# A change to a kernel

A Trainium2 kernel in Tile for eight cores. Each change is traced through the code before it is run; then its result is given, and at the end why.

## The inputs

From the reference program:

~~~python
D_MODEL = 1024
BATCH = 1
SEQ = 512
DEPTH = 2
N_EVEN = (DEPTH + 1) // 2
N_ODD = DEPTH // 2
GRID_W = 64
CONV_DIM = 512
CONV_WIDTH = 31
SSM_DIM = 512
SSM_GROUP = 16
SSM_GROUPS = SSM_DIM // SSM_GROUP
SSM_STATE = 64
MIX_DIM = CONV_DIM + SSM_DIM
AB_IN_DIM = 2 * CONV_DIM + SSM_DIM
NA_HEADS = 16
NA_HEAD_DIM = D_MODEL // NA_HEADS
NA_WIN_ROWS = 8
NA_WIN_COLS = 16
FFN_DIM = -(-(8 * D_MODEL) // (3 * 256)) * 256
NORM_EPS = 1e-6
LN_EPS = 1e-5
MASK_VALUE = -1e30
kernel_name = 'hybrid_conv_s5_natten_encoder'
~~~

The reference program's inputs, by name, type and shape, before any split over the cores:

~~~text
x: bfloat16 [1, 512, 1024]
mix_norm: bfloat16 [2, 1024]
ffn_norm: bfloat16 [2, 1024]
ffn_w_gate: bfloat16 [2, 1024, 2816]
ffn_w_up: bfloat16 [2, 1024, 2816]
ffn_w_down: bfloat16 [2, 2816, 1024]
ab_w_in: bfloat16 [1, 1024, 1536]
conv_w: bfloat16 [1, 31, 512]
conv_b: bfloat16 [1, 512]
conv_ln_g: bfloat16 [1, 512]
conv_ln_b: bfloat16 [1, 512]
ssm_lambda_re: bfloat16 [1, 2, 32, 64]
ssm_lambda_im: bfloat16 [1, 2, 32, 64]
ssm_log_step: bfloat16 [1, 2, 32]
ssm_b_re: bfloat16 [1, 2, 32, 64, 16]
ssm_b_im: bfloat16 [1, 2, 32, 64, 16]
ssm_c_re: bfloat16 [1, 2, 32, 16, 64]
ssm_c_im: bfloat16 [1, 2, 32, 16, 64]
ssm_d: bfloat16 [1, 512]
ssm_glu_w: bfloat16 [1, 512, 512]
ssm_glu_b: bfloat16 [1, 512]
ab_w_out: bfloat16 [1, 1024, 1024]
na_w_qkv: bfloat16 [1, 1024, 3072]
na_q_norm: bfloat16 [1, 64]
na_k_norm: bfloat16 [1, 64]
na_rpb: bfloat16 [1, 16, 15, 31]
na_w_out: bfloat16 [1, 1024, 1024]
~~~

## The kernel

This version passes the check below. Parts that the changes do not touch are left out, as marked.

~~~python
import ml_dtypes
import numpy as np
import concourse.bass as bass
import concourse.tile as tile
from concourse import mybir
BF = mybir.dt.bfloat16
HF = mybir.dt.float16
F32 = mybir.dt.float32
ACT = mybir.ActivationFunctionType
ALU = mybir.AluOpType
AX = mybir.AxisListType
GROUPS = [list(range(8))]
ALL = ("core_a", "core_b", "hbm")
NA, NR = 36, 64
C_M8, C_I8, C_ROT = 8 * NA, 8 * NA + 8, 8 * NA + 16
C_TH = C_ROT + 16 * NR
PADW = 80
MAGIC = 12582912.0
def input_shard_spec():
    return {
        "ffn_w_gate": (None, None, ALL),
        "ffn_w_up": (None, None, ALL),
        "ffn_w_down": (None, ALL, None),
        "conv_w": (None, None, ALL),
        "conv_b": (None, ALL),
        "ssm_lambda_re": (None, None, ALL, None),
        "ssm_lambda_im": (None, None, ALL, None),
        "ssm_log_step": (None, None, ALL),
        "ssm_b_re": (None, None, ALL, None, None),
        "ssm_b_im": (None, None, ALL, None, None),
        "ssm_c_re": (None, None, ALL, None, None),
        "ssm_c_im": (None, None, ALL, None, None),
        "ssm_d": (None, ALL),
        "na_rpb": (None, ALL, None, None),
    }
def _consts():
    ci = np.zeros((128, 192), np.float32)
    ci[:, 64:192] = np.eye(128)
    ci[np.arange(128), np.arange(128) % 64] = 1.0
    cb = np.zeros((128, 640 + 128), np.float32)
    q = np.arange(128)
    c16 = (q // 64) * 8 + q % 8
    def m(cols_q, kc):
        st = np.clip(cols_q - 8, 0, 48)
        ok = (kc[None, :] >= st[:, None]) & (kc[None, :] < st[:, None] + 16)
        return np.where(ok, 0.0, -1e30)
    def order(lo, n):
        return np.concatenate([np.tile(lo + 8 * i + np.arange(8), 8) for i in range(n // 8)])
    cb[:, 0:192] = m(c16, np.concatenate([order(0, 8), order(8, 16)]))
    cb[:, 192:448] = m(16 + c16, np.concatenate([order(8, 16), order(24, 16)]))
    cb[:, 448:640] = m(48 + c16, np.concatenate([order(40, 16), order(56, 8)]))
    pp = (7 - (q % 64) // 8) * 16 + 15 - c16
    cb[pp, 640 + q] = 1.0
    cb[pp, 0:640] = cb[q, 0:640].copy()
    ce = np.zeros((10, C_TH + 256), np.float32)
    e = ce[0:8, 0:8 * NA].reshape(8, 8, NA)
    rot = ce[:, C_ROT:C_TH].reshape(10, 2, 8, NR)
    for gd in range(8):
        bwd = gd >= 4
        pc, pe, k = np.arange(9), np.arange(8), np.arange(NR)
        e[gd, gd, 0:9] = e[gd, gd, 9:18] = (8 - pc) if bwd else pc
        e[gd, gd, 18:26] = e[gd, gd, 26:34] = pe if bwd else 7 - pe
        e[gd, gd, 34:36] = 1
        rot[gd, :, gd] = (NR - 1 - k) if bwd else k
        ce[gd, C_M8 + gd] = 8
        ce[gd, C_I8 + gd] = 1
    for h in range(2):
        o = ce[8 + h, 0:8 * NA].reshape(8, NA)
        o[:, 0:9] = 0.25 + h / 4
        o[:, 9:18] = 0.5 + h / 4
        o[:, 18:26] = 0.25 - h / 4
        o[:, 26:34] = 0.5 - h / 4
        o[:, 34] = 0.25
        rot[8 + h, 0] = 0.25
        ce[8 + h, C_TH:].reshape(2, 128)[:, 64 * h:64 * h + 64] = 1.0
    return ci, cb, ce
def kernel(tc, ins, outs):
    nc = tc.nc
    V, S, P, T = nc.vector, nc.scalar, nc.gpsimd, nc.tensor
    dma = nc.sync.dma_start
    ci_np, cb_np, ce_np = _consts()
    ce_d = nc.inline_tensor(ce_np, name="cec")
    ci_d = nc.inline_tensor(ci_np.astype(ml_dtypes.bfloat16), name="cic")
    cb_d = nc.inline_tensor(cb_np.astype(ml_dtypes.bfloat16), name="cbc")
    import contextlib
    with contextlib.ExitStack() as stack:
# ... lines 87 to 89 left out
        def tl(shape, dt, name, tag=None, bufs=None):
            if tag is None:
                return cur[0].tile(list(shape), dt, name=name)
            return (cur[0] if tag in ("part0", "part1", "rc0", "rc1", "act", "th", "ph", "rnd", "outaT", "outbT") else sb).tile(list(shape), dt, name=name, tag=tag, bufs=bufs)
        def ps(shape=(128, 512), dt=F32, name="pb"):
            return psp.tile(list(shape), dt, name=name, tag="bank")
        def mm(out, lhsT, rhs, start, stop):
            return T.matmul(out, lhsT, rhs, start=start, stop=stop)
        pid = nc.sync.partition_id()
        ENG = mybir.EngineType
        gate_info = mybir.DependencyInfo(mybir.DependencyClass.Sync, mybir.DependencyReason.DATA)
        def gated(inst, after):
            tc.add_manual_dep(inst.ins, after.ins.name, gate_info, reason="gate")
        ci = tl((128, 192), BF, "ci")
        cb = tl((128, 768), BF, "cb")
        VT = tl((128, 96), F32, "VT")
        ones = tl((128, 128), BF, "ones")
        identh = tl((128, 128), HF, "identh")
        bones = tl((128, 128), BF, "bones")
        eps = tl((128, 3), F32, "eps")
        bn = tl((128, 2, 8, 32), BF, "bn")
        wqkv = tl((128, 8, 3, 128), BF, "wqkv")
        wno = tl((128, 8, 1024), BF, "wno")
        wg = [tl((128, 8, 352), BF, f"wg{l}") for l in range(2)]
        wu = [tl((128, 8, 352), BF, f"wu{l}") for l in range(2)]
        wd = [tl((128, 3, 1024), BF, f"wd{l}") for l in range(2)]
        ident, id64 = ci[:, 64:192], ci[:, 0:64]
        x0 = tl((128, 8, 64), F32, "x0", tag="xres", bufs=3)
        def load_ffn(l, after=None):
            g, u, d = wg[l], wu[l], wd[l]
            def put(o, i):
                inst = dma(o, i)
                if after is not None:
                    gated(inst, after)
            for t_, nm in ((g, "ffn_w_gate"), (u, "ffn_w_up")):
                for q in range(2):
                    put(t_[:, 4 * q:4 * q + 4], ins[nm][l].rearrange("(k p) n -> p k n", p=128)[:, 4 * q:4 * q + 4])
            put(d[:, 0:2], ins["ffn_w_down"][l, 0:256].rearrange("(k p) n -> p k n", p=128))
            put(d[0:96, 2], ins["ffn_w_down"][l, 256:352])
        LNEXP, SILU = "natural_log_exp_and_others", "silu_and_others"
        chain = {"act": None}
        def table(name):
            if chain["act"] is None:
                return S.preload_act_table_set(name)
            with tc.issue_after(chain["act"].ins):
                return S.preload_act_table_set(name)
        def rms_gather(xT, gcol, nm, kmajor=False):
# ... lines 137 to 139 left out
            for q in hs:
                S.activation(sq[:, q], xT[:, q], ACT.Square)
                V.tensor_tensor(xg[:, q], xT[:, q],
                                VT[:, gcol + q.start:gcol + q.stop].unsqueeze(2).to_broadcast([128, 4, 64]), ALU.mult)
            pss = ps((128, 64))
            for k in range(8):
                mm(pss[:], ones[:], sq[:, k, :], k == 0, k == 7)
            warm(8)
            rs = tl((128, 64), F32, "rs" + nm, tag="rs", bufs=1)
            pre = table(LNEXP)
            with tc.issue_after(pre.ins):
                S.activation(rs[:], pss[:], ACT.Ln, bias=eps[:, 0:1], scale=1.0 / 1024)
            chain["act"] = S.activation(rs[:], rs[:], ACT.Exp, scale=-0.5)
            hT = [tl((128, 4, 64), HF, f"hT{i}{nm}", tag=f"hT{i}", bufs=1) for i in range(2)]
            hA = [tl((128, 4, 8, 64) if kmajor else (128, 8, 4, 64), HF, f"hA{i}{nm}", tag=f"hA{i}", bufs=2) for i in range(2)]
            pat = "R p k t -> S p k R t" if kmajor else "R p k t -> S p R k t"
            for i, q in enumerate(hs):
                chain["hT"] = V.tensor_tensor(hT[i][:], xg[:, q], rs[:].unsqueeze(1).to_broadcast([128, 4, 64]), ALU.mult)
            with tc.collective(replica_groups=GROUPS, shared_outs=[t[:] for t in hA], sems=2) as cc:
                for i in range(2):
                    cc.remote_dma_broadcast_einops(hA[i][:], hT[i][:], remote_sem=cc.sems[i], repeat=pat)
                for i in range(2):
                    cc.wait_inc(cc.sems[i], 16, acquire=[hA[i][:]])
            if kmajor:
                return lambda k: hA[k // 4][:, k % 4]
            return lambda k: hA[k // 4][:, :, k % 4, :]
        def a2a2(outs_, ins_, pattern):
            with tc.collective(replica_groups=GROUPS, shared_outs=[t[:] for t in outs_], sems=2) as cc:
                for i in range(2):
                    cc.remote_dma_broadcast_einops(outs_[i][:], ins_[i][:], remote_sem=cc.sems[i], rearrange=pattern)
                for i in range(2):
                    cc.wait_inc(cc.sems[i], 16, acquire=[outs_[i][:]])
        def warm(n):
            junk = ps((128, 512))
            for _ in range(n):
                mm(junk[:], ident, wsrc[0], True, True)
        def a2a(out, in_, pattern):
            with tc.collective(replica_groups=GROUPS, shared_outs=[out], sems=1) as cc:
                (recv,) = cc.sems
                cc.remote_dma_broadcast_einops(out, in_, remote_sem=recv, rearrange=pattern)
                cc.wait_inc(recv, 16, acquire=[out])
# ... lines 181 to 191 left out
        lst = tl((8, 1), BF, "lst")
        lraw = tl((8, 2, 64), BF, "lraw")
        ce = tl((10, C_TH + 256), F32, "ce")
        craw = tl((128, 2, 64), BF, "craw")
        braw = tl((64, 2, 8, 16), BF, "braw")
        win = tl((128, 8, 5, 64), BF, "win")
        adma(lst[:], ins["ssm_log_step"][0].rearrange("d g -> (d g)").unsqueeze(1))
        adma(lraw[:, 0, :], ins["ssm_lambda_re"][0].rearrange("d g n -> (d g) n"))
        adma(lraw[:, 1, :], ins["ssm_lambda_im"][0].rearrange("d g n -> (d g) n"))
        adma(ci[:], ci_d[:, :])
        adma(ce[:], ce_d[:, :])
        S.preload_act_table_set(LNEXP)
        pdma = nc.gpsimd.dma_start
# ... lines 205 to 214 left out
        for i, nm in enumerate(("ssm_b_re", "ssm_b_im")):
            dma(braw[:, i], ins[nm][0].rearrange("d g n c -> n (d g) c"))
        dma(vec2[0:15, :], ins["conv_w"][0, 0:30].rearrange("(m two) c -> m (two c)", two=2))
        dma(vec2[15:16, 0:64], ins["conv_w"][0, 30:31])
        dma(vec2[32:40, 0:64], ins["conv_ln_g"][0].rearrange("(r c) -> r c", c=64))
# ... lines 220 to 229 left out
        SG = tl((64, 4, 240), BF, "SG")
        P.memset(SG[:], 0.0)
        JJ = tl((128, 8, 112), BF, "JJ")
        P.memset(JJ[:], 0.0)
        apad = tl((128, 544), HF, "apad")
        P.memset(apad[:], 0.0)
        V.memset(ones[:], 1.0)
        wz = sb.tile([128, 512], BF, name="wz")
        V.memset(wz[:], 0.0)
        wsrc = [wz[:]]
        V.memset(eps[:, 0:1], 1e-6)
        V.memset(eps[:, 1:2], 1e-5)
        V.memset(eps[:, 2:3], MAGIC)
        V.memset(bones[:], 0.0)
        V.memset(bones[0:64, 0:64], 1.0)
        V.memset(bones[64:128, 64:128], 1.0)
        PR = tl((8, 3, 128), F32, "PR")
        t8 = tl((8, 2, 128), F32, "t8")
        dup = lambda a: a.unsqueeze(1).to_broadcast([8, 2, 64])
        two = lambda a: a.rearrange("p (h n) -> p h n", h=2)
        th1, th8 = ce[0:8, C_TH:C_TH + 128], ce[0:8, C_TH + 128:C_TH + 256]
        dt8 = tl((8, 1), F32, "dt8")
        S.activation(dt8[:], lst[:], ACT.Exp)
        V.tensor_scalar(two(t8[:, 0]), dup(lraw[:, 1, :]), dt8[:], 0.15915494309189535, ALU.mult, ALU.mult)
        V.tensor_scalar(t8[:, 1], t8[:, 0], MAGIC, MAGIC, ALU.add, ALU.subtract)
        V.tensor_tensor(th1, t8[:, 0], t8[:, 1], ALU.subtract)
        V.tensor_scalar(two(PR[:, 0]), dup(lraw[:, 0, :]), dt8[:], None, ALU.mult)
        V.tensor_scalar(t8[:, 0], th1, 8.0, None, ALU.mult)
        V.tensor_scalar(t8[:, 1], t8[:, 0], MAGIC, MAGIC, ALU.add, ALU.subtract)
        V.tensor_tensor(th8, t8[:, 0], t8[:, 1], ALU.subtract)
        for i in range(2):
            V.tensor_copy(two(PR[:, 1 + i]), dup(lraw[:, i, :]))
        pt = ps((128, 96), BF)
        T.transpose(pt[:, 0:16], vec1[:], ci[0:16, 64:80])
        V.tensor_copy(VT[:, 0:16], pt[:, 0:16])
        px = ps((128, 8, 64), BF)
        for k in range(8):
            T.transpose(px[:, k, :], xs[:, 128 * k:128 * k + 128], ci[0:64, 64:128])
        sq0 = tl((128, 8, 64), BF, "sq0", tag="sq", bufs=1)
        xg0 = tl((128, 8, 64), F32, "xg0", tag="xg", bufs=1)
        halves = [slice(0, 4), slice(4, 8)]
        for q in halves:
            S.activation(sq0[:, q], px[:, q], ACT.Square)
        for q in halves:
            V.tensor_tensor(xg0[:, q], px[:, q], VT[:, q].unsqueeze(2).to_broadcast([128, 4, 64]), ALU.mult)
        pss = ps((128, 64))
        for k in range(8):
            mm(pss[:], ones[:], sq0[:, k, :], k == 0, k == 7)
        rs0 = tl((128, 64), F32, "rs0", tag="rs", bufs=1)
        S.activation(rs0[:], pss[:], ACT.Ln, bias=eps[:, 0:1], scale=1.0 / 1024)
        S.activation(rs0[:], rs0[:], ACT.Exp, scale=-0.5)
        hT0 = [tl((128, 4, 64), HF, f"hT{i}0", tag=f"hT{i}", bufs=1) for i in range(2)]
        hA0 = [tl((128, 8, 4, 64), HF, f"hA{i}0", tag=f"hA{i}", bufs=2) for i in range(2)]
        for i, q in enumerate(halves):
            last = V.tensor_tensor(hT0[i][:], xg0[:, q], rs0[:].unsqueeze(1).to_broadcast([128, 4, 64]), ALU.mult)
        for hf in range(2):
            P.tensor_copy(win[:, :, 3 - 2 * hf, :], win[:, :, 2 - 2 * hf, :])
        with tc.collective(replica_groups=GROUPS, shared_outs=[t[:] for t in hA0], sems=2) as cc:
            for i in range(2):
                cc.remote_dma_broadcast_einops(hA0[i][:], hT0[i][:], remote_sem=cc.sems[i], repeat="R p k t -> S p R k t")
            for i in range(2):
                cc.wait_inc(cc.sems[i], 16, acquire=[hA0[i][:]])
        h0 = lambda k: hA0[k // 4][:, :, k % 4, :].rearrange("p s (r c) -> p r s c", c=8)
        glw = tl((128, 8, 512), BF, "glw")
        gated(dma(glw[64:128], ins["ssm_glu_w"][0].rearrange("(r p) n -> p r n", p=64)), last)
# ... lines 295 to 297 left out
                dma(wout[64 * hf:64 * hf + 64, 4 * q:4 * q + 4],
                    ins["ab_w_out"][0][512 * hf + 256 * q:512 * hf + 256 * q + 256].rearrange("(r p) n -> p r n", p=64))
        load_ffn(0)
        wq_v = ins["na_w_qkv"][0].rearrange("(k p) n -> p k n", p=128)
        for i in range(3):
            dma(wqkv[:, :, i, :], wq_v[:, :, bass.ds(pid * 128 + 1024 * i, 128)])
        dma(cb[:], cb_d[:, :])
        dma(rp[:, 24:55], ins["na_rpb"][0].rearrange("h r c -> (h r) c"))
        rpd = nc.dram_tensor("rpb_pad", [30, PADW], BF, kind="Internal")
        dma(rpd[:, :], rp[:])
        V.tensor_copy(SG[:, :, 112:128], ci[0:64, 0:64].rearrange("p (g c) -> p g c", g=4))
        pmg, pph = ps((128, 8, NA)), ps((128, 8, NA))
        mm(pmg[:], PR[:, 0, :], ce[0:8, 0:8 * NA], True, True)
        mm(pph[:], ce[:, C_TH:C_TH + 128], ce[:, 0:8 * NA], True, True)
        pq = ps((128, 3, 8))
        mm(pq[:, 0], PR[:, 0, :], ce[0:8, C_M8:C_I8], True, True)
        for i in range(2):
            mm(pq[:, 1 + i], PR[:, 1 + i, :], ce[0:8, C_I8:C_ROT], True, True)
        prot = [ps((128, 8, NR)) for _ in range(2)]
        for i in range(2):
            mm(prot[i][:], ce[:, C_TH + 128:C_TH + 256], ce[:, C_ROT + 512 * i:C_ROT + 512 * i + 512], True, True)
        pb = ps((128, 2, 8, 16))
        mm(pb[:], ci[0:64, 0:128], braw[:], True, True)
        pc = ps((128, 2, 8, 16))
        for i in range(2):
            for hf in range(2):
                mm(pc[64 * hf:64 * hf + 64, i], craw[:, i, :], ident, True, True)
        mg = tl((128, 8, NA), F32, "mg")
        S.activation(mg[:], pmg[:], ACT.Exp)
        m8 = tl((128, 8, 1), F32, "m8")
        S.activation(m8[:, :, 0], pq[:, 0], ACT.Exp)
        S.preload_act_table_set(SILU)
        rn = tl((128, 8, NA), F32, "rn")
        V.tensor_scalar(rn[:], pph[:], MAGIC, MAGIC, ALU.add, ALU.subtract)
        V.tensor_tensor(rn[:], pph[:], rn[:], ALU.subtract)
        sn = tl((128, 8, NA), F32, "sn")
        S.activation(sn[:], rn[:], ACT.Sin, scale=6.2831845)
        L2 = tl((128, 2, 8), F32, "L2")
        V.tensor_copy(L2[:], pq[:, 1:3])
        den = tl((128, 3, 8), F32, "den")
        V.tensor_tensor(den[:, 0:2], L2[:], L2[:], ALU.mult)
        V.tensor_tensor(den[:, 2], den[:, 0], den[:, 1], ALU.add)
        V.reciprocal(den[:, 2], den[:, 2])
        V.tensor_tensor(L2[:], L2[:], den[:, 2:3].to_broadcast([128, 2, 8]), ALU.mult)
        V.tensor_copy(identh[:], ident)
        dec = tl((128, 8, NR), F32, "dec")
        V.tensor_copy(dec[:], m8[:].to_broadcast([128, 8, NR]))
        V.memset(dec[:, 0:4, 0:1], 0.0)
        V.memset(dec[:, 4:8, NR - 1:NR], 0.0)
        ab = tl((128, 8, NA), F32, "ab")
        V.tensor_tensor(ab[:], sn[:], mg[:], ALU.mult)
        wide = {}
        for nm, lo, n in (("ga", 18, 8), ("de", 26, 8), ("al", 0, 9), ("be", 9, 9)):
            wide[nm] = tl((128, 8, n, 16), HF, "w" + nm)
            S.activation(wide[nm][:], ab[:, :, lo:lo + n].unsqueeze(3).to_broadcast([128, 8, n, 16]), ACT.Copy)
        co = tl((128, 8), F32, "co")
        V.tensor_scalar(co[:], ab[:, :, 34], -1.0, None, ALU.add)
        mA = tl((128, 2, 8), F32, "mA")
        mB = tl((128, 2, 8), F32, "mB")
        V.tensor_tensor(mA[:], L2[:], co[:].unsqueeze(1).to_broadcast([128, 2, 8]), ALU.mult)
        V.tensor_tensor(mB[:], L2[:, ::-1], ab[:, :, 35].unsqueeze(1).to_broadcast([128, 2, 8]), ALU.mult)
        cc1 = tl((128, 8), F32, "cc1")
        ci2 = tl((128, 2, 8), F32, "ci2")
        V.tensor_tensor(cc1[:], mA[:, 0], mB[:, 0], ALU.add)
        V.tensor_tensor(ci2[:, 0], mA[:, 1], mB[:, 1], ALU.subtract)
        V.tensor_tensor(ci2[:, 1], mB[:, 1], mA[:, 1], ALU.subtract)
        bt = tl((128, 2, 8, 16), F32, "bt")
        bu = tl((128, 2, 8, 16), F32, "bu")
        V.tensor_tensor(bt[:], pb[:], cc1[:].unsqueeze(1).unsqueeze(3).to_broadcast([128, 2, 8, 16]), ALU.mult)
        V.tensor_tensor(bu[:], pb[:, ::-1], ci2[:].unsqueeze(3).to_broadcast([128, 2, 8, 16]), ALU.mult)
        bc = tl((128, 2, 8, 16), HF, "bc")
        V.tensor_tensor(bc[:], bt[:], bu[:], ALU.add)
        def outer(eng, name, c0, c1, mats, op, nj):
            o = tl((128, 8, nj, 16), HF, name)
            t1 = tl((128, 8, nj, 16), HF, name + "a")
            bm = lambda a: a.unsqueeze(2).to_broadcast([128, 8, nj, 16])
            eng.tensor_tensor(t1[:], wide[c0][:], bm(mats[:, 0]), ALU.mult)
            eng.tensor_tensor(o[:], wide[c1][:], bm(mats[:, 1]), ALU.mult)
            eng.tensor_tensor(o[:], t1[:], o[:], op)
            return o
        Et = outer(V, "Et", "ga", "de", bc, ALU.add, 8)
        ct = tl((128, 2, 8, 16), HF, "ct")
        V.tensor_copy(ct[:], pc[:])
        bst = tl((128, 8, 16), HF, "bst")
        V.tensor_copy(bst[0:64], bc[0:64, 0])
        V.tensor_copy(bst[64:128], bc[64:128, 1])
        def zmm(p, i0, n, kh):
            for k in range(4 * kh, 4 * kh + 4):
                mm(p[:], win[:, k, i0:i0 + n, :].rearrange("p a b -> p (a b)"), h0(k), k == 0, k == 7)
        pu, pzg, pza = ps((64, 512)), ps((128, 512)), ps((128, 512))
        zmm(pu, 4, 1, 0)
        zmm(pzg, 2, 2, 0)
        zmm(pza, 0, 2, 0)
        T.transpose(pt[:, 32:96], vec2[:], ci[0:64, 64:128])
        T.transpose(pt[:, 16:32], vec3[:], ci[0:16, 64:80])
        pe = ps((128, 8, 128), HF)
        for g in range(8):
            T.transpose(pe[:, g, :], Et[:, g].rearrange("p j c -> p (j c)"), identh[:])
        E1 = tl((128, 8, 128), HF, "E1")
        E2 = tl((128, 8, 128), HF, "E2")
        rr = [tl((128, 8, NR), F32, f"rr{i}") for i in range(2)]
        rf = [tl((128, 8, NR), F32, f"rf{i}") for i in range(2)]
        tab = [tl((128, 8, NR), HF, f"tab{i}") for i in range(2)]
        for i in range(2):
            S.activation(rr[i][:], prot[i][:], ACT.Identity, bias=eps[:, 2:3])
            V.scalar_tensor_tensor(rf[i][:].rearrange("p g k -> p (g k)"), rr[i][:].rearrange("p g k -> p (g k)"), MAGIC,
                                   prot[i][:].rearrange("p g k -> p (g k)"), ALU.subtract, ALU.subtract)
        S.activation(E1[:], pe[:], ACT.Copy)
        ctab, stab = tab
        V.tensor_copy(VT[:, 16:96], pt[:, 16:96])
        idh = tl((128, 64), BF, "idh")
        V.tensor_scalar(idh[:], id64, 0.5, None, ALU.mult)
        dg = tl((128, 16, 64), BF, "dg")
        P.tensor_tensor(dg[:], idh[:].unsqueeze(1).to_broadcast([128, 16, 64]),
                        VT[:, 32:48].unsqueeze(2).to_broadcast([128, 16, 64]), ALU.mult)
        G1 = outer(V, "G1", "al", "be", ct, ALU.add, 9)
        dgd = tl((16, 4, 16), BF, "dgd")
        V.tensor_tensor(dgd[:], ci[0:16, 0:16].unsqueeze(1).to_broadcast([16, 4, 16]),
                        VT[0:16, 82:86].unsqueeze(2).to_broadcast([16, 4, 16]), ALU.mult)
        V.tensor_copy(E2[:, :, 0:64], pe[:, :, 64:128])
        V.tensor_scalar(E2[:, :, 64:128], pe[:, :, 0:64], -1.0, None, ALU.mult)
        G2 = outer(P, "G2", "be", "al", ct, ALU.subtract, 9)
        zmm(pu, 4, 1, 1)
        uT = tl((64, 64, 8), HF, "uT")
        S.activation(uT[:].rearrange("p k j -> p (k j)"), pu[:], ACT.Copy)
        zmm(pzg, 2, 2, 1)
        tz = tl((128, 512), HF, "tz")
        S.activation(tz[:], pzg[:], ACT.Tanh, scale=0.5)
        for i in range(2):
            S.activation(tab[i][:], rf[i][:], ACT.Sin, scale=-6.2831845)
        pU = ps((128, 4, 64))
        for g in range(4):
            for j in range(8):
                mm(pU[:, g, :], SG[:, g, 112 - 16 * j:240 - 16 * j], uT[:, :, j], j == 0, j == 7)
        U = tl((128, 4, 64), HF, "U")
        S.activation(U[:], pU[:], ACT.Copy)
        zmm(pza, 0, 2, 1)
        for hf in range(2):
            sl = slice(64 * hf, 64 * hf + 64)
            V.scalar_tensor_tensor(apad[sl, 15 - hf:527 - hf], tz[sl], 1.0, pza[sl], ALU.add, ALU.mult)
        pX = [ps((128, 8, 64)) for _ in range(2)]
        for E_, p in zip((E1, E2), pX):
            for gd in range(8):
                mm(p[:, gd, :], E_[:, gd, :], U[:, gd % 4, :], True, True)
        Kb = tl((16, 4, 15, 16), HF, "Kb")
        for q in range(2):
            pk = ps((16, 2, 15, 16))
            for gg in range(2):
                g = 2 * q + gg
                o = lambda a, b: pk[:, gg, a:b, :].rearrange("p l c -> p (l c)")
                r = lambda gd, a, b: G1[:, gd, a:b, :].rearrange("p l c -> p (l c)")
                mm(o(0, 8), bst[:, 4 + g, :], r(4 + g, 1, 9), True, False)
                mm(o(7, 8), bst[:, g, :], r(g, 0, 1), False, False)
                mm(o(7, 8), ci[0:16, 0:16], dgd[:, g, :], False, True)
                mm(o(8, 15), bst[:, g, :], r(g, 1, 8), True, True)
            S.activation(Kb[:, 2 * q:2 * q + 2], pk[:], ACT.Copy)
        m1 = tl((128, 8, 64), F32, "m1")
        m2 = tl((128, 8, 64), F32, "m2")
        V.tensor_tensor(m1[:], pX[0][:], ctab[:], ALU.mult)
        V.tensor_tensor(m2[:], pX[1][:], stab[:], ALU.mult)
        V.tensor_tensor(m1[:], m1[:], m2[:], ALU.add)
        W = tl((128, 8, 64), HF, "W")
        f = lambda t, a: t[:, 4 * a:4 * a + 4].rearrange("p g k -> p (g k)")
        V.tensor_tensor_scan(f(W, 0), f(dec, 0), f(m1, 0), 0.0, ALU.mult, ALU.add)
        V.tensor_tensor_scan(f(W, 1)[:, ::-1], f(dec, 1)[:, ::-1], f(m1, 1)[:, ::-1], 0.0, ALU.mult, ALU.add)
        P1 = tl((128, 8, 64), HF, "P1")
        P2 = tl((128, 8, 64), HF, "P2")
# ... lines 465 to 467 left out
        gdel = tl((8, 8, 64), BF, "gdel")
        V.tensor_scalar(gdel[:], ci[0:8, 0:8].unsqueeze(2).to_broadcast([8, 8, 64]), 0.5, None, ALU.mult)
        V.tensor_copy(x0[:], px[:])
        AY = tl((128, 512), HF, "AY")
        AR = tl((128, 8, 64), HF, "AR")
        tord = lambda a: a.rearrange("p (r s c) -> p s r c", r=8, s=8)
        sord = lambda a: a.rearrange("p (s r c) -> p s r c", r=8, s=8)
        pcv = ps((64, 512))
        for m in range(16):
            mm(pcv[:], dg[:, m, :], apad[:, 2 * m:2 * m + 512], m == 0, m == 15)
        ayc = S.activation(sord(AY[0:64]), tord(pcv[:]), ACT.Identity, bias=VT[0:64, 86:87])
        S.preload_act_table(ACT.Gelu_apprx_tanh)
        a2a(AR[0:64], AY[0:64].rearrange("p (s t) -> p s t", s=8), "R p S t -> S p R t")
        for q in range(4):
            ld = dma(wno[:, 2 * q:2 * q + 2], ins["na_w_out"][0].rearrange("(k p) n -> p k n", p=128)[:, 2 * q:2 * q + 2])
            if q == 0:
                gated(ld, ayc)
        pT = ps((128, 4, 128))
        for g in range(4):
            for j in range(8):
                mm(pT[:, g, :], SG[0:16, 0, 112 - 16 * j:240 - 16 * j],
                   Kb[:, g, 7 - j:15 - j, :].rearrange("p l c -> p (l c)"), j == 0, j == 7)
        TT = tl((128, 4, 128), HF, "TT")
        S.activation(TT[:], pT[:], ACT.Copy)
        pY = ps((128, 4, 64))
        for g in range(4):
            mm(pY[:, g, :], TT[:, g, :], U[:, g, :], True, False)
            fl = lambda t, gd, a: t[:, gd, a:a + 8, :].rearrange("p j c -> p (j c)")
            mm(pY[:, g, 1:64], fl(G1, g, 1), P1[:, g, 0:63], False, False)
            mm(pY[:, g, 1:64], fl(G2, g, 1), P2[:, g, 0:63], False, False)
            mm(pY[:, g, 0:63], fl(G1, 4 + g, 0), P1[:, 4 + g, 1:64], False, False)
            mm(pY[:, g, 0:63], fl(G2, 4 + g, 0), P2[:, 4 + g, 1:64], False, True)
        Yg = tl((128, 4, 64), HF, "Yg")
        S.activation(Yg[:], pY[:], ACT.Gelu_apprx_tanh)
        S.preload_act_table_set(LNEXP)
        warm(3)
        pm = ps((64, 64))
        for r in range(8):
            mm(pm[:], ones[0:64, 0:64], AR[0:64, r, :], r == 0, r == 7)
        mean = tl((64, 64), F32, "mean")
        V.tensor_scalar(mean[:], pm[:], 1.0 / 512, None, ALU.mult)
        xc = tl((64, 8, 64), F32, "xc")
        V.tensor_tensor(xc[:], AR[0:64], mean[:].unsqueeze(1).to_broadcast([64, 8, 64]), ALU.subtract)
        pyt = ps((128, 64, 8))
        for j in range(8):
            for g in range(4):
                mm(pyt[64:128, :, j], JJ[:, j, 48 - 16 * g:112 - 16 * g], Yg[:, g, :], g == 0, g == 3)
        last = V.tensor_copy(sord(AY[64:128]), tord(pyt[64:128].rearrange("p k j -> p (k j)")))
        a2a(AR[64:128], AY[64:128].rearrange("p (s t) -> p s t", s=8), "R p S t -> S p R t")
        warm(3)
        sqc = tl((64, 8, 64), BF, "sqc")
        S.activation(sqc[:], xc[:], ACT.Square)
        bt64 = lambda c: VT[0:64, c:c + 8].unsqueeze(2).to_broadcast([64, 8, 64])
        V.tensor_tensor(xc[:], xc[:], bt64(64), ALU.mult)
        pv = ps((64, 64))
        for r in range(8):
            mm(pv[:], ones[0:64, 0:64], sqc[:, r, :], r == 0, r == 7)
        pg = ps((128, 8, 64))
        mm(pg[64:128], glb[:], gdel[:], True, False)
        warm(3)
        rsv = tl((64, 64), F32, "rsv")
        S.activation(rsv[:], pv[:], ACT.Ln, bias=eps[0:64, 1:2], scale=1.0 / 512)
        S.activation(rsv[:], rsv[:], ACT.Exp, scale=-0.5)
        S.preload_act_table_set(SILU)
        V.tensor_tensor(xc[:], xc[:], rsv[:].unsqueeze(1).to_broadcast([64, 8, 64]), ALU.mult)
        mix = tl((128, 8, 64), HF, "mix")
        V.tensor_tensor(xc[:], xc[:], bt64(72), ALU.add)
        S.activation(mix[0:64], xc[:], ACT.Silu)
        for ro in range(8):
            for r in range(8):
                mm(pg[64:128, ro, :], glw[64:128, r, 64 * ro:64 * ro + 64], AR[64:128, r, :], False, ro == 7 and r == 7)
        warm(3)
        tg = tl((128, 8, 64), HF, "tg")
        chain["act"] = S.activation(tg[64:128], pg[64:128], ACT.Tanh)
        V.scalar_tensor_tensor(mix[64:128], tg[64:128], 1.0, AR[64:128], ALU.add, ALU.mult)
        def proj_res(w, src, x, nm):
            xn = tl((128, 8, 64), F32, "x" + nm, tag="xres", bufs=3)
            for dh in range(2):
                p = ps((128, 4, 64))
                for d in range(4 * dh, 4 * dh + 4):
                    for r in range(8):
                        mm(p[:, d - 4 * dh, :], w[:, r, 128 * d:128 * d + 128], src[:, r, :], r == 0, r == 7)
                q = slice(4 * dh, 4 * dh + 4)
                V.tensor_tensor(xn[:, q], p[:], x[:, q], ALU.add)
            return xn
        x1 = proj_res(wout, mix, x0, "1")
        region.__exit__(None, None, None)
        FT = ((0, 128), (128, 128), (256, 96))
# ... lines 556 to 578 left out
        def evac(i, out, p):
            if i % 2 == 0:
                S.activation(out, p, ACT.Copy)
            else:
                V.tensor_copy(out, p)
        def ffn(l, x, nm):
# ... lines 585 to 596 left out
            for dh in range(2):
                q = slice(4 * dh, 4 * dh + 4)
                p = ps((128, 4, 64))
                for r in range(8):
                    mm(p[:], ident, rc[dh][:, r], r == 0, r == 7)
                V.tensor_tensor(xn[:, q], p[:], x[:, q], ALU.add)
            return xn
        cur[0] = sb
# ... lines 605 to 607 left out
        BM = tl((128, 2, 640), BF, "BM")
        for h in range(2):
            for o, lo, n, kc in ((0, 0, 64, 8), (64, 64, 128, 16), (192, 0, 128, 0), (320, 128, 128, 16),
                                 (448, 0, 128, 0), (576, 128, 64, 16)):
                c = n // 8
                P.tensor_tensor(BM[:, h, o:o + n].rearrange("p (r j c) -> p r j c", j=8, c=8),
                                bn[:, h, :, kc:kc + c].rearrange("p j (r c) -> p r j c", c=8),
                                cb[:, o:o + n].rearrange("p (r j c) -> p r j c", j=8, c=8), ALU.add)
        qkg = tl((128, 2), F32, "qkg")
        V.tensor_scalar(qkg[:, 0:1], VT[:, 80:81], 0.125, None, ALU.mult)
        V.tensor_copy(qkg[:, 1:2], VT[:, 81:82])
        qz = tl((128, 2, 8, 64), HF, "qz")
        P.memset(qz[64:128, 0], 0.0)
        P.memset(qz[0:64, 1], 0.0)
        hk = rms_gather(x2, 8, "1", kmajor=True)
        with tc.manual_schedule(engines={ENG.PE, ENG.Activation}):
            pqk = [ps((128, 512)) for _ in range(2)]
# ... lines 625 to 628 left out
            VB = ((0, 1), (1, 2), (3, 2), (5, 2), (7, 1))
# ... lines 630 to 632 left out
            def vproj(i):
                c0, cn = VB[i]
                p = pv_[0:64 * cn, i] if i < 4 else pv5[0:64 * cn]
                for k in range(8):
                    mm(p, hk(k)[:, c0:c0 + cn, :].rearrange("p r t -> p (r t)"), wqkv[:, k, 2, :], k == 0, k == 7)
# ... lines 638 to 643 left out
            pn = [ps((128, 512)) for _ in range(2)]
            mm(pn[0][:], bones[:], sqs[0][:], True, True)
            vproj(1)
            mm(pn[1][:], bones[:], sqs[1][:], True, True)
            for i in range(2, 5):
                vproj(i)
            for i in range(2):
                sd = tl((128, 512), F32, f"qsd{i}")
                S.activation(sd[:], pn[i][:], ACT.Ln, bias=eps[:, 0:1], scale=1.0 / 64)
                chain["act"] = S.activation(sd[:], sd[:], ACT.Exp, scale=-0.5)
                if i == 0:
                    V.scalar_tensor_tensor(kn[:], pqk[1][:], qkg[:, 1:2], sd[:], ALU.mult, ALU.mult)
                else:
                    for h in range(2):
                        hs = slice(64 * h, 64 * h + 64)
# ... lines 659 to 664 left out
            OT = tl((128, 8, 64), HF, "OT")
            st = {}
            def scores(b):
# ... lines 668 to 671 left out
                for h in range(2):
                    mm(p[:, h, 0:tw], cb[:, 640:768], BM[:, h, bo:bo + tw], True, False)
                    mm(p[:, h, 0:tw], qz[:, h, 2 * b:2 * b + 2, :].rearrange("p r t -> p (r t)"),
                       kn[:, 64 * VB[b][0]:64 * VB[b][0] + tw], False, True)
                nm = tl((128, 2), F32, f"nm{b}")
                V.tensor_reduce(nm[:], p[:, :, 0:tw], axis=AX.X, op=ALU.max, negate=True)
                pr = tl((128, 2, 256), BF, f"pr{b}")
                sm = tl((128, 2), F32, f"sm{b}")
# ... lines 680 to 685 left out
            def trans(b):
                wid, pr = st[b]
                ptp = ps((128, 2, 2, 128), BF)
                pts = tl((128, 2, 2, 128), BF, f"pts{b}")
                for i in range(2):
                    for h in range(2):
                        w0 = (0, wid[0])[i]
                        T.transpose(ptp[0:wid[i], i, h, :], pr[:, h, w0:w0 + wid[i]], ident)
                for i in range(2):
                    evac(i, pts[0:wid[i], i], ptp[0:wid[i], i])
                st[b] = (wid, pts)
            def av(b):
                wid, pts = st[b]
                pO = ps((128, 2, 128))
                for h in range(2):
                    for i in range(2):
                        mm(pO[:, h], vt[b + i][:], pts[0:wid[i], i, h, :], i == 0, i == 1)
                for h in range(2):
                    hs = slice(64 * h, 64 * h + 64)
                    evac(h, OT[hs, 2 * b:2 * b + 2, :].rearrange("p r t -> p (r t)"), pO[hs, h])
# ... lines 706 to 717 left out
        OR = tl((128, 8, 64), HF, "OR")
# ... lines 719 to 723 left out
        XR = tl((128, 8, 64), HF, "XR")
# ... lines 725 to 759 left out
~~~

## The check

Each version is built for the chip and then run in the instruction-level simulator with its race detector on. The run must end, and the outputs must be finite and agree with the reference within bounds. A version can fail by a data race, a semaphore race, a deadlock, NaN or inf, wrong values, a read of memory that it has not written, or a refusal by the build. The simulator fills memory that was never written with NaN and refuses most reads of bytes that still belong to an earlier tile. Tile gives a tile its slot at its first write; tiles of one tag take their slots in the order in which the code first writes them, while other ready work may be reordered; a deadlock over slots is found when the kernel is built.

## Change 1, to the kernel above

~~~diff
--- before.py
+++ after.py
@@ -12,8 +12,8 @@
 GROUPS = [list(range(8))]
 ALL = ("core_a", "core_b", "hbm")
 NA, NR = 36, 64
-C_M8, C_I8, C_ROT = 8 * NA, 8 * NA + 8, 8 * NA + 16
-C_TH = C_ROT + 16 * NR
+C_ROT = 8 * NA
+C_TH = C_ROT + 8 * NR
 PADW = 80
 MAGIC = 12582912.0
 def input_shard_spec():
@@ -54,16 +54,14 @@
     cb[pp, 0:640] = cb[q, 0:640].copy()
     ce = np.zeros((10, C_TH + 256), np.float32)
     e = ce[0:8, 0:8 * NA].reshape(8, 8, NA)
-    rot = ce[:, C_ROT:C_TH].reshape(10, 2, 8, NR)
+    rot = ce[:, C_ROT:C_TH].reshape(10, 8, NR)
     for gd in range(8):
         bwd = gd >= 4
         pc, pe, k = np.arange(9), np.arange(8), np.arange(NR)
         e[gd, gd, 0:9] = e[gd, gd, 9:18] = (8 - pc) if bwd else pc
         e[gd, gd, 18:26] = e[gd, gd, 26:34] = pe if bwd else 7 - pe
         e[gd, gd, 34:36] = 1
-        rot[gd, :, gd] = (NR - 1 - k) if bwd else k
-        ce[gd, C_M8 + gd] = 8
-        ce[gd, C_I8 + gd] = 1
+        rot[gd, gd] = (NR - 1 - k) if bwd else k
     for h in range(2):
         o = ce[8 + h, 0:8 * NA].reshape(8, NA)
         o[:, 0:9] = 0.25 + h / 4
@@ -71,7 +69,6 @@
         o[:, 18:26] = 0.25 - h / 4
         o[:, 26:34] = 0.5 - h / 4
         o[:, 34] = 0.25
-        rot[8 + h, 0] = 0.25
         ce[8 + h, C_TH:].reshape(2, 128)[:, 64 * h:64 * h + 64] = 1.0
     return ci, cb, ce
 def kernel(tc, ins, outs):
@@ -106,7 +103,7 @@
         ones = tl((128, 128), BF, "ones")
         identh = tl((128, 128), HF, "identh")
         bones = tl((128, 128), BF, "bones")
-        eps = tl((128, 3), F32, "eps")
+        eps = tl((128, 4), F32, "eps")
         bn = tl((128, 2, 8, 32), BF, "bn")
         wqkv = tl((128, 8, 3, 128), BF, "wqkv")
         wno = tl((128, 8, 1024), BF, "wno")
@@ -240,10 +237,12 @@
         V.memset(eps[:, 0:1], 1e-6)
         V.memset(eps[:, 1:2], 1e-5)
         V.memset(eps[:, 2:3], MAGIC)
+        V.memset(eps[:, 3:4], 1.5707963)
         V.memset(bones[:], 0.0)
         V.memset(bones[0:64, 0:64], 1.0)
         V.memset(bones[64:128, 64:128], 1.0)
-        PR = tl((8, 3, 128), F32, "PR")
+        PR = tl((8, 128), F32, "PR")
+        lrl = tl((8, 2, 128), BF, "lrl")
         t8 = tl((8, 2, 128), F32, "t8")
         dup = lambda a: a.unsqueeze(1).to_broadcast([8, 2, 64])
         two = lambda a: a.rearrange("p (h n) -> p h n", h=2)
@@ -253,12 +252,12 @@
         V.tensor_scalar(two(t8[:, 0]), dup(lraw[:, 1, :]), dt8[:], 0.15915494309189535, ALU.mult, ALU.mult)
         V.tensor_scalar(t8[:, 1], t8[:, 0], MAGIC, MAGIC, ALU.add, ALU.subtract)
         V.tensor_tensor(th1, t8[:, 0], t8[:, 1], ALU.subtract)
-        V.tensor_scalar(two(PR[:, 0]), dup(lraw[:, 0, :]), dt8[:], None, ALU.mult)
+        V.tensor_scalar(two(PR[:]), dup(lraw[:, 0, :]), dt8[:], None, ALU.mult)
         V.tensor_scalar(t8[:, 0], th1, 8.0, None, ALU.mult)
         V.tensor_scalar(t8[:, 1], t8[:, 0], MAGIC, MAGIC, ALU.add, ALU.subtract)
         V.tensor_tensor(th8, t8[:, 0], t8[:, 1], ALU.subtract)
         for i in range(2):
-            V.tensor_copy(two(PR[:, 1 + i]), dup(lraw[:, i, :]))
+            V.tensor_copy(two(lrl[:, i]), dup(lraw[:, i, :]))
         pt = ps((128, 96), BF)
         T.transpose(pt[:, 0:16], vec1[:], ci[0:16, 64:80])
         V.tensor_copy(VT[:, 0:16], pt[:, 0:16])
@@ -307,15 +306,13 @@
         dma(rpd[:, :], rp[:])
         V.tensor_copy(SG[:, :, 112:128], ci[0:64, 0:64].rearrange("p (g c) -> p g c", g=4))
         pmg, pph = ps((128, 8, NA)), ps((128, 8, NA))
-        mm(pmg[:], PR[:, 0, :], ce[0:8, 0:8 * NA], True, True)
+        mm(pmg[:], PR[:], ce[0:8, 0:8 * NA], True, True)
         mm(pph[:], ce[:, C_TH:C_TH + 128], ce[:, 0:8 * NA], True, True)
-        pq = ps((128, 3, 8))
-        mm(pq[:, 0], PR[:, 0, :], ce[0:8, C_M8:C_I8], True, True)
+        pq = ps((128, 2, 8))
         for i in range(2):
-            mm(pq[:, 1 + i], PR[:, 1 + i, :], ce[0:8, C_I8:C_ROT], True, True)
-        prot = [ps((128, 8, NR)) for _ in range(2)]
-        for i in range(2):
-            mm(prot[i][:], ce[:, C_TH + 128:C_TH + 256], ce[:, C_ROT + 512 * i:C_ROT + 512 * i + 512], True, True)
+            mm(pq[:, i], lrl[:, i, :], ci[0:8, 0:8], True, True)
+        prot = ps((128, 8, NR))
+        mm(prot[:], ce[:, C_TH + 128:C_TH + 256], ce[:, C_ROT:C_TH], True, True)
         pb = ps((128, 2, 8, 16))
         mm(pb[:], ci[0:64, 0:128], braw[:], True, True)
         pc = ps((128, 2, 8, 16))
@@ -324,8 +321,6 @@
                 mm(pc[64 * hf:64 * hf + 64, i], craw[:, i, :], ident, True, True)
         mg = tl((128, 8, NA), F32, "mg")
         S.activation(mg[:], pmg[:], ACT.Exp)
-        m8 = tl((128, 8, 1), F32, "m8")
-        S.activation(m8[:, :, 0], pq[:, 0], ACT.Exp)
         S.preload_act_table_set(SILU)
         rn = tl((128, 8, NA), F32, "rn")
         V.tensor_scalar(rn[:], pph[:], MAGIC, MAGIC, ALU.add, ALU.subtract)
@@ -333,7 +328,7 @@
         sn = tl((128, 8, NA), F32, "sn")
         S.activation(sn[:], rn[:], ACT.Sin, scale=6.2831845)
         L2 = tl((128, 2, 8), F32, "L2")
-        V.tensor_copy(L2[:], pq[:, 1:3])
+        V.tensor_copy(L2[:], pq[:])
         den = tl((128, 3, 8), F32, "den")
         V.tensor_tensor(den[:, 0:2], L2[:], L2[:], ALU.mult)
         V.tensor_tensor(den[:, 2], den[:, 0], den[:, 1], ALU.add)
@@ -341,7 +336,8 @@
         V.tensor_tensor(L2[:], L2[:], den[:, 2:3].to_broadcast([128, 2, 8]), ALU.mult)
         V.tensor_copy(identh[:], ident)
         dec = tl((128, 8, NR), F32, "dec")
-        V.tensor_copy(dec[:], m8[:].to_broadcast([128, 8, NR]))
+        V.tensor_copy(dec[:, 0:4], mg[:, 0:4, 8:9].to_broadcast([128, 4, NR]))
+        V.tensor_copy(dec[:, 4:8], mg[:, 4:8, 0:1].to_broadcast([128, 4, NR]))
         V.memset(dec[:, 0:4, 0:1], 0.0)
         V.memset(dec[:, 4:8, NR - 1:NR], 0.0)
         ab = tl((128, 8, NA), F32, "ab")
@@ -375,56 +371,57 @@
             eng.tensor_tensor(o[:], wide[c1][:], bm(mats[:, 1]), ALU.mult)
             eng.tensor_tensor(o[:], t1[:], o[:], op)
             return o
-        Et = outer(V, "Et", "ga", "de", bc, ALU.add, 8)
-        ct = tl((128, 2, 8, 16), HF, "ct")
-        V.tensor_copy(ct[:], pc[:])
-        bst = tl((128, 8, 16), HF, "bst")
-        V.tensor_copy(bst[0:64], bc[0:64, 0])
-        V.tensor_copy(bst[64:128], bc[64:128, 1])
         def zmm(p, i0, n, kh):
             for k in range(4 * kh, 4 * kh + 4):
                 mm(p[:], win[:, k, i0:i0 + n, :].rearrange("p a b -> p (a b)"), h0(k), k == 0, k == 7)
         pu, pzg, pza = ps((64, 512)), ps((128, 512)), ps((128, 512))
         zmm(pu, 4, 1, 0)
         zmm(pzg, 2, 2, 0)
-        zmm(pza, 0, 2, 0)
         T.transpose(pt[:, 32:96], vec2[:], ci[0:64, 64:128])
         T.transpose(pt[:, 16:32], vec3[:], ci[0:16, 64:80])
+        zmm(pza, 0, 2, 0)
+        Et = outer(V, "Et", "ga", "de", bc, ALU.add, 8)
+        V.tensor_copy(VT[:, 16:96], pt[:, 16:96])
+        idh = tl((128, 64), BF, "idh")
+        V.tensor_scalar(idh[:], id64, 0.5, None, ALU.mult)
+        dg = tl((128, 16, 64), BF, "dg")
+        dgi = P.tensor_tensor(dg[:], idh[:].unsqueeze(1).to_broadcast([128, 16, 64]),
+                        VT[:, 32:48].unsqueeze(2).to_broadcast([128, 16, 64]), ALU.mult)
+        ct = tl((128, 2, 8, 16), HF, "ct")
+        V.tensor_copy(ct[:], pc[:])
+        bst = tl((128, 8, 16), HF, "bst")
+        V.tensor_copy(bst[0:64], bc[0:64, 0])
+        V.tensor_copy(bst[64:128], bc[64:128, 1])
         pe = ps((128, 8, 128), HF)
         for g in range(8):
             T.transpose(pe[:, g, :], Et[:, g].rearrange("p j c -> p (j c)"), identh[:])
         E1 = tl((128, 8, 128), HF, "E1")
         E2 = tl((128, 8, 128), HF, "E2")
-        rr = [tl((128, 8, NR), F32, f"rr{i}") for i in range(2)]
-        rf = [tl((128, 8, NR), F32, f"rf{i}") for i in range(2)]
         tab = [tl((128, 8, NR), HF, f"tab{i}") for i in range(2)]
-        for i in range(2):
-            S.activation(rr[i][:], prot[i][:], ACT.Identity, bias=eps[:, 2:3])
-            V.scalar_tensor_tensor(rf[i][:].rearrange("p g k -> p (g k)"), rr[i][:].rearrange("p g k -> p (g k)"), MAGIC,
-                                   prot[i][:].rearrange("p g k -> p (g k)"), ALU.subtract, ALU.subtract)
+        rr = tl((128, 8, NR), F32, "rr")
+        rf = tl((128, 8, NR), F32, "rf")
+        fg = lambda a: a[:].rearrange("p g k -> p (g k)")
+        S.activation(rr[:], prot[:], ACT.Identity, bias=eps[:, 2:3])
+        V.scalar_tensor_tensor(fg(rf), fg(rr), MAGIC, fg(prot), ALU.subtract, ALU.subtract)
+        S.activation(rr[:], rf[:], ACT.Abs)
         S.activation(E1[:], pe[:], ACT.Copy)
         ctab, stab = tab
-        V.tensor_copy(VT[:, 16:96], pt[:, 16:96])
-        idh = tl((128, 64), BF, "idh")
-        V.tensor_scalar(idh[:], id64, 0.5, None, ALU.mult)
-        dg = tl((128, 16, 64), BF, "dg")
-        P.tensor_tensor(dg[:], idh[:].unsqueeze(1).to_broadcast([128, 16, 64]),
-                        VT[:, 32:48].unsqueeze(2).to_broadcast([128, 16, 64]), ALU.mult)
         G1 = outer(V, "G1", "al", "be", ct, ALU.add, 9)
         dgd = tl((16, 4, 16), BF, "dgd")
         V.tensor_tensor(dgd[:], ci[0:16, 0:16].unsqueeze(1).to_broadcast([16, 4, 16]),
                         VT[0:16, 82:86].unsqueeze(2).to_broadcast([16, 4, 16]), ALU.mult)
         V.tensor_copy(E2[:, :, 0:64], pe[:, :, 64:128])
         V.tensor_scalar(E2[:, :, 64:128], pe[:, :, 0:64], -1.0, None, ALU.mult)
-        G2 = outer(P, "G2", "be", "al", ct, ALU.subtract, 9)
+        with tc.issue_after(dgi.ins):
+            G2 = outer(P, "G2", "be", "al", ct, ALU.subtract, 9)
         zmm(pu, 4, 1, 1)
         uT = tl((64, 64, 8), HF, "uT")
         S.activation(uT[:].rearrange("p k j -> p (k j)"), pu[:], ACT.Copy)
         zmm(pzg, 2, 2, 1)
         tz = tl((128, 512), HF, "tz")
         S.activation(tz[:], pzg[:], ACT.Tanh, scale=0.5)
-        for i in range(2):
-            S.activation(tab[i][:], rf[i][:], ACT.Sin, scale=-6.2831845)
+        S.activation(tab[0][:], rr[:], ACT.Sin, bias=eps[:, 3:4], scale=-6.2831845)
+        S.activation(tab[1][:], rf[:], ACT.Sin, scale=-6.2831845)
         pU = ps((128, 4, 64))
         for g in range(4):
             for j in range(8):
@@ -489,6 +486,13 @@
                    Kb[:, g, 7 - j:15 - j, :].rearrange("p l c -> p (l c)"), j == 0, j == 7)
         TT = tl((128, 4, 128), HF, "TT")
         S.activation(TT[:], pT[:], ACT.Copy)
+        pm = ps((64, 64))
+        for r in range(8):
+            mm(pm[:], ones[0:64, 0:64], AR[0:64, r, :], r == 0, r == 7)
+        mean = tl((64, 64), F32, "mean")
+        V.tensor_scalar(mean[:], pm[:], 1.0 / 512, None, ALU.mult)
+        xc = tl((64, 8, 64), F32, "xc")
+        V.tensor_tensor(xc[:], AR[0:64], mean[:].unsqueeze(1).to_broadcast([64, 8, 64]), ALU.subtract)
         pY = ps((128, 4, 64))
         for g in range(4):
             mm(pY[:, g, :], TT[:, g, :], U[:, g, :], True, False)
@@ -500,14 +504,6 @@
         Yg = tl((128, 4, 64), HF, "Yg")
         S.activation(Yg[:], pY[:], ACT.Gelu_apprx_tanh)
         S.preload_act_table_set(LNEXP)
-        warm(3)
-        pm = ps((64, 64))
-        for r in range(8):
-            mm(pm[:], ones[0:64, 0:64], AR[0:64, r, :], r == 0, r == 7)
-        mean = tl((64, 64), F32, "mean")
-        V.tensor_scalar(mean[:], pm[:], 1.0 / 512, None, ALU.mult)
-        xc = tl((64, 8, 64), F32, "xc")
-        V.tensor_tensor(xc[:], AR[0:64], mean[:].unsqueeze(1).to_broadcast([64, 8, 64]), ALU.subtract)
         pyt = ps((128, 64, 8))
         for j in range(8):
             for g in range(4):
~~~

### Trace

1. The diff in order.
   - Constants: `C_M8` and `C_I8` go, `C_ROT` = 288, `C_TH` = 288 + 512 = 800.
   - `_consts`: `rot` becomes (10, 8, 64); the 0.25 phase rows and the 8 and 1 columns go.
   - `eps` gains a fourth column, memset to 1.5707963.
   - `PR` shrinks to (8, 128); new `lrl` (8, 2, 128) BF.
   - `pq` becomes (128, 2, 8), fed from `lrl` and `ci[0:8, 0:8]`; `prot` is one bank instead of two.
   - `m8` goes; `dec` is copied from `mg`.
   - `Et`, `ct`, `bst`, the `VT` copy, `idh` and `dg` move around the `zmm` calls; G2 is put under `tc.issue_after(dgi.ins)`.
   - One `rr` and one `rf`; an Abs is added; tab[0] is a Sin with a bias.
   - `pm`, `mean` and `xc` move before `pY`; one `warm(3)` goes.

2. Constants. `ce` is (10, 1056). `e` takes columns 0..287, `rot` 288..799, and the theta blocks 800..927 and 928..1055. `ce[:, C_ROT:C_TH].reshape(10, 8, NR)` splits a unit-step axis of 512 into 8 × 64, so NumPy returns a view and the writes reach `ce`. For gd = 0, `rot[0, 0]` = 0..63; for gd = 3 the same; for gd = 7 it is 63..0. The rows 8 and 9 of `rot` are now zero. The printed users of the old names `C_M8` and `C_I8` are all removed; the left-out lines cannot be checked for them.

3. The matmul for `prot`: lhsT `ce[:, 928:1056]` is (10, 128), rhs `ce[:, 288:800]` is (10, 512), output 512 fp32, one bank. Do the ones in rows 8 and 9 of the lhsT add anything? They meet zero rows, so no. For group gd, `prot[p, gd, k]` = th8[gd, p] · k or · (63 − k).

4. Does the new table equal the old one? Before, tab[0] was the sine of the phase plus a quarter turn, hence the cosine. Now rr = prot + MAGIC rounded, and rf = (rr − MAGIC) − prot = −f with |f| ≤ 0.5. Abs gives |f| in `rr`. Sin then sees π/2 − 2π|f|, which runs from π/2 to about −π/2. That sine is cos 2πf, even in f, so the sign of rf does not matter. tab[1] sees −2π · (−f), as before. Sample: f = 0.25 gives 0 for the cosine and 1 for the sine. The values agree.

5. Buffers of that chain. `rr` is written by Identity, read by the V instruction, then overwritten by Abs. Is the overwrite ordered? Abs reads `rf`, which that same V instruction writes, so a data dependency holds it back as well as the tracked write-after-read. `rf` stays for tab[1]. The V instruction has one SBUF tensor input and one PSUM tensor input, which respects the PSUM page's limit of one PSUM tensor. The bias `eps[:, 3:4]` is a (128, 1) fp32 column, written by a V memset before its read. Abs and Identity are fillers of every table set according to the Trainium skill's page on ScalarE activation LUTs, so the SILU preload serves both.

6. `dec`. For gd < 4, `e[gd, gd, 8]` is pc[8] = 8; for gd ≥ 4, `e[gd, gd, 0]` is 8 − 0 = 8. `mg` is the Exp of PR times those exponents, so `mg[:, 0:4, 8:9]` and `mg[:, 4:8, 0:1]` both equal exp(8·PR), the old `m8`. The two copies cover groups 0..3 and 4..7, all 64 columns each, and the two memsets still follow. `mg` is not altered later; `ab` only reads it.

7. `pq`. `lrl[:, i]` is (8, 128), filled through `two(...)` from bf16 `lraw`, an exact copy. `ci[0:8, 0:8]` is the 8 × 8 identity, bf16, loaded by `adma(ci[:], ...)`. Both operands are bf16, K = 8, M = 128, N = 8. Two starts share the bank: the second clears bits but not data, and columns 0..7 are already complete, so nothing is lost. The read moves from `pq[:, 1:3]` to `pq[:]`, with re and im in the same order. `PR[:]` still holds lambda_re times dt in all eight rows.

8. PSUM slots. The bank count of the pool is in unprinted lines; eight is the most that the memory has. First-write order: pt, px, pss, pmg, pph, pq, prot, pb fills eight. `pc` takes the slot of pss, freed by the Ln. pu, pzg and pza need three: pmg is freed by Exp, pph by the two `rn` operations, pq by the `L2` copy, none of which needs a later bank. Live then: pt, px, prot, pb, pc, pu, pzg, pza = 8. Can `pe` stall for ever? pb is freed by bt and bu, pc by the `ct` copy, pt by the `VT` copy, whose transposes precede pe's first write. None needs pe. This list is one bank shorter than before the change.

9. The moved transposes into `pt` now lie between the half-groups of pzg and pza. By the PSUM page a 2-byte transpose clears the bits of its own bank; do pzg or pza share it? Two live tiles never share a bank, so the open sums keep their bits. The `VT` copy of 16:96 follows both transposes, which fill 32:96 and 16:32.

10. G2 under `issue_after`. The edges run from three P instructions to `dgi`, an earlier P instruction. `dg` needs `idh` and `VT`, both from V, and the `VT` copy needs pt's transposes. None of these needs G2, so no cycle appears. G2 reads `wide` and `ct`, all SBUF, legal for GpSimd, and `ct` is written before G1 and G2 in code. `Et` needs only `wide` and `bc`. `bst` is written before the `pk` matmuls.

11. `pm` before `pY`. It reads `AR[0:64]`, produced by the first `a2a`, whose wait acquires it and precedes in the code. Could V or PE block while a peer waits on this core? The peers need `AY[0:64]`, sent after `ayc`, which depends on `pcv` and not on `mean`, `pY` or the second exchange. So the receive completes. `AR[64:128]` is disjoint and still unread here. `pm` takes a bank freed by an earlier tile and is released by the `tensor_scalar` that writes `mean`. `xc` later is scaled after `sqc`, unchanged. The removed `warm(3)` wrote only junk that nothing reads and carried no wait.

12. Space. `ce` loses 2112 bytes per partition, one rr and one rf 4096, `PR` with `lrl` 512 net, `m8` 32; `eps` gains 4. SBUF use falls.

13. Forecast. No fault was found in the printed lines. The riskiest new access is the in-place Abs into `rr` feeding the biased Sin; it is closed by `S.activation(rr[:], rf[:], ACT.Abs)` depending on `rf`, and by the range of π/2 − 2π|f|. The remaining doubt lies in unprinted lines that might use a removed name. The version is expected to pass.

Verdict before the run: it passes the check (chance of passing: 92 in 100).

### Result

The version passed the check.

## Why change 1 passed

A near version read memory that it had not written, or went out of bounds:

~~~text
concourse.bass_interp.WorkerFailure: Worker process crashed during simulation: 1 (exit code 1), 2 (exit code 1), 3 (exit code 1), 4 (exit code 1), 5 (exit code 1), 6 (exit code 1), 7 (exit code 1), 8 (exit code 1)
Worker 1 raised RuntimeError: Attempt to read data for psum tensor pb_195 (id: 1) accessed memory that's uninitialized
(The other workers' errors are in this exception's `raised`, and on stderr.)
~~~

From that version to this one:

~~~diff
--- before.py
+++ after.py
@@ -372,4 +372,13 @@
             eng.tensor_tensor(o[:], t1[:], o[:], op)
             return o
+        def zmm(p, i0, n, kh):
+            for k in range(4 * kh, 4 * kh + 4):
+                mm(p[:], win[:, k, i0:i0 + n, :].rearrange("p a b -> p (a b)"), h0(k), k == 0, k == 7)
+        pu, pzg, pza = ps((64, 512)), ps((128, 512)), ps((128, 512))
+        zmm(pu, 4, 1, 0)
+        zmm(pzg, 2, 2, 0)
+        T.transpose(pt[:, 32:96], vec2[:], ci[0:64, 64:128])
+        T.transpose(pt[:, 16:32], vec3[:], ci[0:16, 64:80])
+        zmm(pza, 0, 2, 0)
         Et = outer(V, "Et", "ga", "de", bc, ALU.add, 8)
         V.tensor_copy(VT[:, 16:96], pt[:, 16:96])
@@ -384,13 +393,4 @@
         V.tensor_copy(bst[0:64], bc[0:64, 0])
         V.tensor_copy(bst[64:128], bc[64:128, 1])
-        def zmm(p, i0, n, kh):
-            for k in range(4 * kh, 4 * kh + 4):
-                mm(p[:], win[:, k, i0:i0 + n, :].rearrange("p a b -> p (a b)"), h0(k), k == 0, k == 7)
-        pu, pzg, pza = ps((64, 512)), ps((128, 512)), ps((128, 512))
-        zmm(pu, 4, 1, 0)
-        zmm(pzg, 2, 2, 0)
-        T.transpose(pt[:, 32:96], vec2[:], ci[0:64, 64:128])
-        T.transpose(pt[:, 16:32], vec3[:], ci[0:16, 64:80])
-        zmm(pza, 0, 2, 0)
         pe = ps((128, 8, 128), HF)
         for g in range(8):
~~~

The place that could break is the order between the two late transposes into `pt` and the copy that reads them. `pt` is filled in two parts: columns 0:16 early, from `vec1`, and columns 16:96 only by `T.transpose(pt[:, 32:96], vec2[:], ...)` and `T.transpose(pt[:, 16:32], vec3[:], ...)`.

The change moves `V.tensor_copy(VT[:, 16:96], pt[:, 16:96])` up to just after `Et`. It also moves the `zmm` block with both transposes above `Et`, so the copy still comes after its writers. Tile orders accesses by their order in the code, so the copy waits for both transposes.

In the near version the copy and `dg` stand above that block. At the copy only `pt[:, 0:16]` had been written. Nothing earlier in the code supplies 16:96, so no wait can exist, and the simulator stopped on "psum tensor pb_195 ... uninitialized". The message names no code tile, but between the two versions `pt` is the only bank with a read that stands ahead of its writers in one and behind them in the other.

The deciding rule comes from the message (a read of unwritten PSUM is refused) and the code order. The outputs, computed with the changed phase table, `dec`, `lrl` and the earlier `pm`, also agreed with the reference.

On a chip. No chip run of this version is shown, and a pass in the simulator leaves that open.

The trace in hindsight. The forecast was right. Step 9 decided it: the `VT` copy of 16:96 follows both transposes, which fill 32:96 and 16:32; that is the order the near version broke. Step 13 instead named the Abs into `rr` as riskiest, though its closing line holds. Step 13 is wrong in one word: the Abs is not in place, since it reads `rf` and writes `rr`, as step 5 says. Recounted: 1584 − 1056 = 528 columns, or 2112 bytes; `PR` with `lrl` saves 512; the eight-bank list in step 8 is eight names. Step 8 rested on an unprinted pool size, and step 2 on unprinted lines not using `C_M8` or `C_I8`; the pass settles both doubts for this build.

To carry over. When a copy out of a PSUM tile that is filled in parts is moved earlier, check that every part it reads is written above it in the code, since Tile can make a read wait only for a write that stands before it.
